# Dilated mixer, third group: rescheduling of the cross-group merge and of the transposes that follow it

A Trainium2 kernel in Tile, reviewed for correctness before it was run.

## The reference

~~~python
import math
import jax
import jax.numpy as jnp
from jax import lax
import numpy as np
D_MODEL = 1024
BATCH = 1
SEQ = 1024
DEPTH = 2
N_MIXERS = 2
N_MLA_LAYERS = (DEPTH + 1) // 2
N_DIL_LAYERS = DEPTH // 2
MLA_HEADS = 16
MLA_NOPE = 64
MLA_ROPE = 32
MLA_QK = MLA_NOPE + MLA_ROPE
MLA_V = 64
Q_LORA = 3 * D_MODEL // 8
KV_LORA = D_MODEL // 4
MLA_IN = Q_LORA + KV_LORA + MLA_ROPE
ROPE_THETA = 10000.0
Q_BLOCK = 128
DIL_GROUPS = ((128, 1), (512, 4), (2048, 16))
N_DIL_GROUPS = len(DIL_GROUPS)
DIL_HEADS = 16
DIL_HEAD_DIM = 64
DIL_IN = N_DIL_GROUPS * 3 * DIL_HEADS * DIL_HEAD_DIM
N_BUCKETS = 32
MAX_DISTANCE = 1024
D_FF = 4 * D_MODEL
N_MOD = 6
EPS = 1e-6
kernel_name = "hybrid_mla_dilated_encoder"
def rms_norm(x, g):
    xf = x.astype(jnp.float32)
    y = xf * lax.rsqrt(jnp.mean(xf * xf, axis=-1, keepdims=True) + EPS)
    return (y * g.astype(jnp.float32)).astype(x.dtype)
def rope(x, pos):
    half = x.shape[-1] // 2
    inv = 1.0 / (ROPE_THETA ** (jnp.arange(half, dtype=jnp.float32) / half))
    ang = pos.astype(jnp.float32)[..., None] * inv
    ang = ang.reshape(ang.shape[:2] + (1,) * (x.ndim - 3) + (half,))
    cos, sin = jnp.cos(ang), jnp.sin(ang)
    x1 = x[..., :half].astype(jnp.float32)
    x2 = x[..., half:].astype(jnp.float32)
    out = jnp.concatenate([x1 * cos - x2 * sin, x2 * cos + x1 * sin], axis=-1)
    return out.astype(x.dtype)
def t5_bucket(rel):
    nb = N_BUCKETS // 2
    max_exact = nb // 2
    ret = jnp.where(rel > 0, nb, 0)
    n = jnp.abs(rel)
    nf = jnp.maximum(n, 1).astype(jnp.float32)
    large = max_exact + (jnp.log(nf / max_exact) / math.log(MAX_DISTANCE / max_exact)
                         * (nb - max_exact)).astype(jnp.int32)
    large = jnp.minimum(large, nb - 1)
    return ret + jnp.where(n < max_exact, n, large)
def dense_attention(q, k, v, scale):
    B, S, H, Dk = q.shape
    nq = S // Q_BLOCK
    qb = jnp.moveaxis(q.reshape(B, nq, Q_BLOCK, H, Dk), 1, 0)
    def block(qi):
        s = jnp.einsum('bqhd,bkhd->bhqk', qi, k, preferred_element_type=jnp.float32) * scale
        p = jax.nn.softmax(s, axis=-1).astype(v.dtype)
        return jnp.einsum('bhqk,bkhd->bqhd', p, v)
    o = lax.map(block, qb)
    return jnp.moveaxis(o, 0, 1).reshape(B, S, H, v.shape[-1])
def mla_mixer(h, pos, w_in, g_qa, w_qb, g_kva, w_kvb, g_q, g_k, w_o):
    B, S, _ = h.shape
    proj = h @ w_in
    q_lat = proj[..., :Q_LORA]
    kv_lat = proj[..., Q_LORA:Q_LORA + KV_LORA]
    k_rope = rope(proj[..., Q_LORA + KV_LORA:], pos)
    q = (rms_norm(q_lat, g_qa) @ w_qb).reshape(B, S, MLA_HEADS, MLA_QK)
    kv = (rms_norm(kv_lat, g_kva) @ w_kvb).reshape(B, S, MLA_HEADS, MLA_NOPE + MLA_V)
    q = jnp.concatenate([q[..., :MLA_NOPE], rope(q[..., MLA_NOPE:], pos)], axis=-1)
    k = jnp.concatenate([kv[..., :MLA_NOPE],
                         jnp.broadcast_to(k_rope[:, :, None, :], (B, S, MLA_HEADS, MLA_ROPE))],
                        axis=-1)
    v = kv[..., MLA_NOPE:]
    q = rms_norm(q, g_q)
    k = rms_norm(k, g_k)
    o = dense_attention(q, k, v, MLA_QK ** -0.5)
    return o.reshape(B, S, MLA_HEADS * MLA_V) @ w_o
def _to_residues(t, dilation):
    B, S = t.shape[:2]
    L = S // dilation
    t = t.reshape((B, L, dilation) + t.shape[2:])
    t = jnp.moveaxis(t, 2, 1)
    return t.reshape((B * dilation, L) + t.shape[3:])
def _from_residues(t, batch, dilation):
    L = t.shape[1]
    t = t.reshape((batch, dilation, L) + t.shape[2:])
    t = jnp.moveaxis(t, 1, 2)
    return t.reshape((batch, L * dilation) + t.shape[3:])
def dilated_group(q, k, v, pos, bias_table, window, dilation):
    B, S, H, Dh = q.shape
    half = window // (2 * dilation)
    blk = half
    L = S // dilation
    nb = -(-L // blk)
    Lp = nb * blk
    padq = Lp - L
    N = B * dilation
    qr, kr, vr, pr = (_to_residues(t, dilation) for t in (q, k, v, pos))
    qb = jnp.pad(qr, ((0, 0), (0, padq), (0, 0), (0, 0))).reshape(N, nb, blk, H, Dh)
    def key_blocks(t):
        pad = [(0, 0), (blk, padq + blk)] + [(0, 0)] * (t.ndim - 2)
        t = jnp.pad(t, pad).reshape((N, nb + 2, blk) + t.shape[2:])
        return jnp.concatenate([t[:, :-2], t[:, 1:-1], t[:, 2:]], axis=2)
    kb, vb, pk = key_blocks(kr), key_blocks(vr), key_blocks(pr)
    pq = jnp.pad(pr, ((0, 0), (0, padq))).reshape(N, nb, blk)
    qi = jnp.arange(nb)[:, None] * blk + jnp.arange(blk)[None, :]
    ki = jnp.arange(nb)[:, None] * blk - blk + jnp.arange(3 * blk)[None, :]
    valid = ((ki[:, None, :] >= 0) & (ki[:, None, :] < L)
             & (jnp.abs(qi[:, :, None] - ki[:, None, :]) <= half))
    bucket = t5_bucket(pk[:, :, None, :] - pq[:, :, :, None])
    bias = jnp.moveaxis(bias_table[bucket], -1, 2).astype(jnp.float32)
    s = jnp.einsum('nbqhd,nbkhd->nbhqk', qb, kb,
                   preferred_element_type=jnp.float32) * (DIL_HEAD_DIM ** -0.5) + bias
    s = jnp.where(valid[None, :, None], s, -jnp.inf)
    lse = jax.nn.logsumexp(s, axis=-1)
    p = jnp.exp(s - lse[..., None]).astype(v.dtype)
    o = jnp.einsum('nbhqk,nbkhd->nbqhd', p, vb).reshape(N, Lp, H, Dh)[:, :L]
    lse = jnp.moveaxis(lse, 2, 3).reshape(N, Lp, H)[:, :L]
    return _from_residues(o, B, dilation), _from_residues(lse, B, dilation)
def dilated_mixer(h, pos, w_in, g_q, g_k, rel_bias, w_o):
    B, S, _ = h.shape
    proj = (h @ w_in).reshape(B, S, N_DIL_GROUPS, 3, DIL_HEADS, DIL_HEAD_DIM)
    outs, lses = [], []
    for gi, (window, dilation) in enumerate(DIL_GROUPS):
        q = rms_norm(proj[:, :, gi, 0], g_q[gi])
        k = rms_norm(proj[:, :, gi, 1], g_k[gi])
        v = proj[:, :, gi, 2]
        table = rel_bias[:, gi * DIL_HEADS:(gi + 1) * DIL_HEADS]
        o, lse = dilated_group(q, k, v, pos, table, window, dilation)
        outs.append(o)
        lses.append(lse)
    o_all = jnp.stack(outs, axis=0)
    wts = jax.nn.softmax(jnp.stack(lses, axis=0), axis=0)
    o = jnp.einsum('gbsh,gbshd->bshd', wts.astype(o_all.dtype), o_all)
    return o.reshape(B, S, DIL_HEADS * DIL_HEAD_DIM) @ w_o
def setup_inputs(seed: int = 0) -> dict:
    key = jax.random.key(seed)
    ks = jax.random.split(key, 24)
    f32 = jnp.float32
    nrm = lambda k, shape, s: jax.random.normal(k, shape, f32) * s
    gain = lambda k, shape: 1.0 + 0.05 * jax.random.normal(k, shape, f32)
    D = D_MODEL
    return {
        "x": nrm(ks[0], (BATCH, SEQ, D), 1.0),
        "c": nrm(ks[1], (BATCH, D), 1.0),
        "positions": jnp.broadcast_to(jnp.arange(SEQ, dtype=jnp.int32), (BATCH, SEQ)),
        "ada_w": nrm(ks[2], (DEPTH, D, N_MOD * D), 0.5 * D ** -0.5),
        "ada_b": nrm(ks[3], (DEPTH, N_MOD * D), 0.02),
        "norm_mix": gain(ks[4], (DEPTH, D)),
        "norm_mlp": gain(ks[5], (DEPTH, D)),
        "mlp_w1": nrm(ks[6], (DEPTH, D, D_FF), D ** -0.5),
        "mlp_w2": nrm(ks[7], (DEPTH, D_FF, D), D_FF ** -0.5),
        "mla_w_in": nrm(ks[8], (N_MLA_LAYERS, D, MLA_IN), D ** -0.5),
        "mla_g_qa": gain(ks[9], (N_MLA_LAYERS, Q_LORA)),
        "mla_w_qb": nrm(ks[10], (N_MLA_LAYERS, Q_LORA, MLA_HEADS * MLA_QK), Q_LORA ** -0.5),
        "mla_g_kva": gain(ks[11], (N_MLA_LAYERS, KV_LORA)),
        "mla_w_kvb": nrm(ks[12], (N_MLA_LAYERS, KV_LORA, MLA_HEADS * (MLA_NOPE + MLA_V)), KV_LORA ** -0.5),
        "mla_g_q": gain(ks[13], (N_MLA_LAYERS, MLA_QK)),
        "mla_g_k": gain(ks[14], (N_MLA_LAYERS, MLA_QK)),
        "mla_w_o": nrm(ks[15], (N_MLA_LAYERS, MLA_HEADS * MLA_V, D), (MLA_HEADS * MLA_V) ** -0.5),
        "dil_w_in": nrm(ks[16], (N_DIL_LAYERS, D, DIL_IN), D ** -0.5),
        "dil_g_q": gain(ks[17], (N_DIL_LAYERS, N_DIL_GROUPS, DIL_HEAD_DIM)),
        "dil_g_k": gain(ks[18], (N_DIL_LAYERS, N_DIL_GROUPS, DIL_HEAD_DIM)),
        "dil_w_o": nrm(ks[19], (N_DIL_LAYERS, DIL_HEADS * DIL_HEAD_DIM, D), (DIL_HEADS * DIL_HEAD_DIM) ** -0.5),
        "rel_bias": nrm(ks[20], (N_BUCKETS, N_DIL_GROUPS * DIL_HEADS), 0.3),
    }
def reference(x, c, positions, ada_w, ada_b, norm_mix, norm_mlp, mlp_w1, mlp_w2,
              mla_w_in, mla_g_qa, mla_w_qb, mla_g_kva, mla_w_kvb, mla_g_q, mla_g_k, mla_w_o,
              dil_w_in, dil_g_q, dil_g_k, dil_w_o, rel_bias):
    B, S, D = x.shape
    cond = jax.nn.silu(c)
    for i in range(DEPTH):
        mod = (cond @ ada_w[i] + ada_b[i]).reshape(B, N_MOD, D)
        shift1, scale1, gate1 = mod[:, 0, None, :], mod[:, 1, None, :], mod[:, 2, None, :]
        shift2, scale2, gate2 = mod[:, 3, None, :], mod[:, 4, None, :], mod[:, 5, None, :]
        h = rms_norm(x, norm_mix[i]) * (1 + scale1) + shift1
        j = i // N_MIXERS
        if i % N_MIXERS == 0:
            y = mla_mixer(h, positions, mla_w_in[j], mla_g_qa[j], mla_w_qb[j], mla_g_kva[j],
                          mla_w_kvb[j], mla_g_q[j], mla_g_k[j], mla_w_o[j])
        else:
            y = dilated_mixer(h, positions, dil_w_in[j], dil_g_q[j], dil_g_k[j], rel_bias, dil_w_o[j])
        x = x + gate1 * y
        h = rms_norm(x, norm_mlp[i]) * (1 + scale2) + shift2
        x = x + gate2 * (jnp.square(jax.nn.relu(h @ mlp_w1[i])) @ mlp_w2[i])
    return x
_drawn_inputs = setup_inputs
def setup_inputs(seed=0):
    import zlib
    import numpy as np
    out = dict(_drawn_inputs(seed))
    spreads = {}
    factors = {'norm_mix': 8.0,
     'mla_g_qa': 8.0,
     'mla_w_qb': 2.748,
     'mla_g_kva': 8.0,
     'mla_g_q': 8.0,
     'mla_g_k': 8.0,
     'dil_g_q': 8.0,
     'dil_g_k': 8.0,
     'rel_bias': 5.849}
    for name, (base, spread) in spreads.items():
        noise = np.random.default_rng([zlib.crc32(name.encode()), seed]).standard_normal(out[name].shape)
        drawn = base * np.exp(spread * noise) if base else spread * noise
        out[name] = jnp.asarray(drawn.astype(out[name].dtype))
    for name, factor in factors.items():
        out[name] = (out[name] * factor).astype(out[name].dtype)
    return out
~~~

## The kernel before

This version passed the check below.

Parts that the change does not touch are left out, as marked.

~~~python
import math
from contextlib import ExitStack
from fractions import Fraction
import concourse.bass as bass
import concourse.tile as tile
from concourse import mybir
from concourse.masks import make_identity
F32 = mybir.dt.float32
F32R = mybir.dt.float32r
F16 = mybir.dt.float16
BF16 = mybir.dt.bfloat16
I32 = mybir.dt.int32
AF = mybir.ActivationFunctionType
ALU = mybir.AluOpType
AX = mybir.AxisListType
PSUM = bass.MemoryType.PSUM
DRAM = bass.MemoryType.DRAM
P = 128
D = 1024
S = 1024
NT = 8
ND = 8
EPS = 1e-6
H = 16
QL, KL, NR = 384, 256, 32
QK = 96
FF = 4096
NEG = -1.0e30
ROPE_INV = [1.0, 0.5623413324356079, 0.3162277638912201, 0.17782793939113617, 0.10000000149011612,
# ... lines 30 to 32 left out
TURN = "0.15915494309189533576888376337251436203445964574045644874766734405889679763422653509011380276625308595607"
SIN = [6.283185307179272, -41.34170223990397, 81.60524914911338, -76.70584755192637, 42.058135154406145,
       -15.081487582176214, 3.6658800799569424]
class K:
    def __init__(self, ctx, tc, a, ng=29):
        self.ctx, self.tc, self.nc, self.a = ctx, tc, tc.nc, a
        nc = tc.nc
        self.cp = ctx.enter_context(tc.tile_pool(name="const", bufs=1))
        self.gp = ctx.enter_context(tc.tile_pool(name="gran", bufs=ng))
        self.tp = ctx.enter_context(tc.tile_pool(name="tmp", bufs=4))
        self.sp = ctx.enter_context(tc.tile_pool(name="small", bufs=4))
        nc.vector.memset(self.sp.tile([P, 32], F32, tag="pad", bufs=1, name="pad"), 0.0)
        self.dp = ctx.enter_context(tc.tile_pool(name="scratch", bufs=1, space=DRAM))
# ... lines 46 to 48 left out
    def aux(self, n):
        self.ax = ExitStack()
        self.ap = self.ax.enter_context(self.tc.tile_pool(name=self.nm("aux"), bufs=n, reuse_waits="tile"))
    def aux_end(self):
        self.ax.close()
    def X(self, name, shape=(P, 1024), dt=F32R):
        return self.ap.tile(list(shape), dt, tag="x", name=self.nm(name))
    def Z(self, name, shape=(P, 1024), dt=F32R):
        return (self.zp or self.ap).tile(list(shape), dt, tag="x", name=self.nm(name))
# ... lines 58 to 60 left out
    def G(self, name, shape=(P, 1024), dt=F32R):
        return self.gp.tile(list(shape), dt, tag="g", name=self.nm(name))
    def T(self, name, shape=(P, 512), dt=F32, tag="t2"):
        return self.tp.tile(list(shape), dt, tag=tag, name=self.nm(name))
    def sm(self, name, n, dt=F32, bufs=6):
        return self.sp.tile([P, n], dt, tag=f"s{n}", bufs=bufs, name=self.nm(name))
    def C(self, name, shape, dt=F32):
        return self.cp.tile(list(shape), dt, tag=name, name=name)
    def M(self, name, shape, dt=F32):
        return self.mp.tile(list(shape), dt, tag=name, name=name)
    def setup(self):
# ... lines 72 to 78 left out
        self.gates = self.dp.tile([4, 1024], F32, name="gates")
        self.onerow = self.dp.tile([1, S], F32, name="onerow")
# ... lines 81 to 125 left out
    def consts(self, psp):
        nc = self.nc
        ps = psp.tile([P, 512], F32, tag="b1", name=self.nm("psc"))
# ... lines 129 to 145 left out
    def ada_cols2(self, l, c, acc, psp, tag):
        ps = psp.tile([P, 512], F32, tag=tag, name=self.nm("psac"))
# ... lines 148 to 153 left out
    def pin_from(self, mark, engine=None):
        bb = self.nc.cur_bb.bb.instructions
        last = {}
        for n, i in enumerate(bb):
            prev, last[i.engine] = last.get(i.engine), i
            if n >= mark and prev is not None and engine in (None, i.engine):
                self.tc.add_manual_dep(i, prev.name, mybir.DependencyInfo(
# ... lines 161 to 177 left out
    def ada_end(self, l, s, acc, row, psp, tag):
        nc = self.nc
        PS = lambda: psp.tile([P, 512], F32, tag=tag, bufs={"m": 8, "t": 3}.get(tag), name=self.nm("psac"))
# ... lines 181 to 191 left out
    def ada_step(self, psp, tag, ahead=1):
        nc = self.nc
        store, self.ada_store = self.ada_store, None
        cur = self.ada_cur.pop(0) if len(self.ada_cur) == ahead or not self.ada_todo and self.ada_cur else None
        if self.ada_todo:
            l, s, j = self.ada_todo.pop(0)
# ... lines 198 to 250 left out
    def xT(self, xh, d, psp, tag):
        ps = psp.tile([P, 512], F32, tag=tag, bufs={"h": 2, "m": 8}.get(tag), name=self.nm("pst"))
# ... lines 253 to 279 left out
    def h_steps(self, xs, mods, alloc=None, halloc=None, pin=False, act=False, keep=None):
        Hh, at = self.h_at()
        xh = []
        steps = [lambda psp, tag: xh.extend(self.xhat(xs, alloc, pin, act))]
        for d in range(ND):
            steps.append(lambda psp, tag, d=d: self.h_store(Hh, d, self.xT(xh, d, psp, tag), mods(), act=act or pin and d % 2 == 0,
                                                            alloc=halloc, keep=keep))
        return at, steps
    def h_forms(self, xs0, xs1, mods, xalloc):
# ... lines 289 to 294 left out
        def form(name, src, pin=False):
            g = [self.G("hf", (P, 2, 512)) for _ in range(2)]
            nc.scalar.activation(g[0], src, AF.Copy)
            lo = nc.vector.tensor_tensor(g[1], src, g[0].bitcast(F32), op=ALU.subtract)
# ... lines 299 to 361 left out
    def rope_tables(self):
# ... lines 363 to 365 left out
        N = 128
# ... lines 367 to 384 left out
        for k in range(5):
# ... lines 386 to 388 left out
            for j, src in enumerate((a1, a2)):
                x = acc if k == 0 and j == 0 else pr
                tss(x, src, float(c), 1.0, op0=ALU.mult, op1=ALU.mult)
                frac(x)
# ... lines 393 to 416 left out
    def rope(self, eng, out, x, cos, sin, n, name):
        u, w, u2, w2 = (self.mp.tile([P, n, 16], F32, tag=f"rp{n}", bufs=4, name=self.nm(name + k))
# ... lines 419 to 437 left out
    def mla(self, xs, ada0, xs1, mods, tail):
        nc, a, tc = self.nc, self.a, self.tc
        LT = [[[], []], [[], []]]
# ... lines 441 to 444 left out
        gq = self.M("gq", [QK, 1])
        def heads_load(hf, i):
            if i < 3:
                return self.load(a["mla_w_qb"][0, i * P : (i + 1) * P, hf * 768 : (hf + 1) * 768], (P, 768), "wqr")
            return self.load(a["mla_w_kvb"][0, (i - 3) * P : (i - 2) * P, hf * 1024 : (hf + 1) * 1024], (P, 1024), "wkvr")
        def heads_split(i, raw):
            n, alloc = (768, 768, 768, 1024, 1024)[i], self.X if i < 4 else self.G
# ... lines 452 to 456 left out
        with tc.tile_pool(name="psA", bufs=2, space=PSUM, reuse_waits="tile") as psp:
# ... lines 458 to 467 left out
            B1 = lambda name: psp.tile([P, 512], F32, tag="b1", name=self.nm(name))
            Q = lambda name: psp.tile([P, 512], F32, tag="q", bufs=4, name=self.nm(name))
            def psums(t):
                if t % 2 == 0:
                    psums.kv = psp.tile([P, 2, 256], F32, tag="kv", name=self.nm("psin"))
                return Q("psin")[:, 0:416], psums.kv[:, t % 2, :]
            def project(pq, pkv, h, t, d):
                tl = slice((t % 4) * P, (t % 4 + 1) * P)
                for ps, o, n in ((pq, 0, 416), (pkv, 416, 256)):
                    hh, hl, wh, wl = h(0, d)[:, tl], h(1, d)[:, tl], wi[d][0][:, o : o + n], wi[d][1][:, o : o + n]
                    for k, (x, w) in enumerate(((hh, wh), (hh, wl), (hl, wh))):
                        self.pinned(nc.tensor.matmul(ps, x, w, start=d == 0 and k == 0 and (n == 416 or t % 2 == 0),
                                                     stop=d == ND - 1 and k == 2 and (n == 416 or t % 2 == 1)))
            def latent(pq, pkv, t):
                ms = self.sm("lms", 2)
# ... lines 483 to 568 left out
            for t in (4, 6):
                ps = [psums(t), psums(t + 1)]
                for d in range(ND):
                    if t == 4:
                        steps.pop(0)(psp, "b1")
                    if d > (1 if t == 4 else 4) and todo:
                        tp, m = todo.pop(0)
                        latents(tp, lats[tp], m, B1("pslt"))
                    for i in range(2):
                        project(*ps[i], at1, t + i, d)
                    if t == 6 and 0 < d < 6:
                        w0.append(heads_split(d - 1, hraw[d - 1]))
                lats.append([latent(*ps[i], t + i) for i in range(2)])
# ... lines 582 to 586 left out
        qkv = self.dp.tile([H, S, 256], F32, name="qkv")
        hw = [w0, []]
        heads, maxes = {}, {}
        md, ld, rd = (self.dp.tile([H, S], F32, name=x) for x in ("mrow", "lrow", "rrow"))
# ... lines 591 to 593 left out
        def prep(h, part, pt):
            hd = heads[h]
            if part == 0:
# ... lines 597 to 599 left out
                hd["v"] = self.mp.tile([P, 1040], F32R, tag="hv", bufs=3, name=self.nm("hv"))
# ... lines 601 to 636 left out
        with tc.tile_pool(name="psB", bufs=8, space=PSUM, reuse_waits="tile") as psp:
            B = lambda name: psp.tile([P, 512], F32, tag="b", name=self.nm(name))
            raw = None
            for hf in range(2):
                w = hw[hf]
                for t in range(NT):
                    ts = slice(t * P, (t + 1) * P)
# ... lines 644 to 677 left out
                    for b in range(2):
                        qr = st[b][:, :, 64:96]
                        self.rope(nc.gpsimd, qr, qr, *(self.cs[k][:, t : t + 1, :].broadcast_to([P, 4, 16])
                                                       for k in ("cos", "sin")), 4, "qr")
                        h0 = hf * 8 + b * 4
                        nc.sync.dma_start(out=qkv[h0 : h0 + 4, ts, :].rearrange("h t e -> t h e"), in_=st[b])
                    if hf == 0:
                        if t == 0:
                            latents(2, lats[2], 2, B("pslt"))
# ... lines 687 to 703 left out
        O = [[[None] * 4 for _ in range(2)] for _ in range(2)]
        oTd = self.dp.tile([4, 2, P, 2, 512], F32, name="moTd")
        OT = {}
        with tc.tile_pool(name="psC", bufs=2, space=PSUM, reuse_waits="tile") as psp:
            PT = lambda name: psp.tile([P, 512], F32, tag="t", bufs=3, name=self.nm(name))
            ps_av, ps_p = {}, {}
            def scores(n):
                h, kt = divmod(n, 8)
                hd = heads[h]
                ps = [psp.tile([P, 512], F32, tag="s", bufs=3, name=self.nm("pss")) for _ in range(2)]
# ... lines 714 to 725 left out
            def weights(n, ps):
                p, ph, pl = self.G("p", dt=F32), self.G("ph"), self.G("pl")
                for b in range(2):
                    nc.scalar.activation(p[:, b * 512 : (b + 1) * 512], ps[b], AF.Exp)
                self.split(ph, pl, p, nc.gpsimd if n % 2 and n < N - 12 else None)
                ps_p[n] = ph, pl
            def av(n):
                h, kt = divmod(n, 8)
                if kt == 0:
                    ps_av[h] = [psp.tile([P, 512], F32, tag="av", name=self.nm("pav")) for _ in range(2)]
# ... lines 736 to 791 left out
            N = 8 * H
# ... lines 793 to 850 left out
    def proj_res(self, O, order, wo, gate, xs, mods, xalloc, done, more, first=None):
        nc = self.nc
        with self.tc.tile_pool(name="psO", bufs=2 if first else 6, space=PSUM, reuse_waits="tile") as psp:
# ... lines 854 to 865 left out
            def Y():
                n = Y.n = Y.n + 1
                return (first if first and n % 6 < 4 else psp).tile([P, 512], F32, tag="y", name=self.nm("psy"))
# ... lines 869 to 910 left out
    def mlp7(self, l, early, R, steps, xd, out, more=(), nxt=None, keep=None):
        nc, a = self.nc, self.a
        NP = FF // 256
        tt = lambda o, x, y, op=ALU.add: nc.vector.tensor_tensor(o, x, y, op=op)
        uf = self.dp.tile([7, NP, P, 512], F32, name=f"uf{l}")
        UF = {n: i for i, n in enumerate(("L11", "S1", "L12", "L22", "S3", "S2", "S4"))}
        prod = [("L11", "R11"), ("L12", "R21"), ("S4", "R22"), ("L22", "T4"), ("S1", "T1"), ("S2", "T2"), ("S3", "T3")]
        order, order2 = ([prod[i - 1] for i in o] for o in ((1, 6, 2, 7, 5, 4, 3), (1, 6, 5, 2, 3, 7, 4)))
        with self.tc.tile_pool(name="psM", bufs=8, space=PSUM, reuse_waits="tile") as psp:
            M = lambda: psp.tile([P, 512], F32, tag="m", name=self.nm("psm"))
# ... lines 921 to 926 left out
            def w_sums(L, q):
                S = [self.X("ws", (P, 2, 4, P), F32) for _ in range(2)]
# ... lines 929 to 984 left out
            def d_form(i, g, ld):
# ... lines 986 to 988 left out
                def split(x):
                    r.extend(self.X("d" + k, (P, 2, 512)) for k in "hl")
                    self.split(*r[-2:], x)
                split(u)
# ... lines 993 to 1008 left out
            def down(ps, f, t, first, last):
                uh, ul, wh, wl = f
                ts = slice(t * P, (t + 1) * P)
                for k in range(2):
                    self.mm3(ps, uh[:, k, ts], ul[:, k, ts], wh[:, k, :], wl[:, k, :], first and k == 0, last and k == 1)
            Ls, eloads, eforms = early
            E = len(Ls)
# ... lines 1016 to 1021 left out
            N = len(seq)
# ... lines 1023 to 1025 left out
            def quarters(c, raws={}):
# ... lines 1027 to 1030 left out
                for n, x in q.items():
                    if not (c < E and n in ("L11", "L12")):
                        us[c].L[n] = x
                w_sums(us[c].L, q)
# ... lines 1035 to 1051 left out
            for c in range(NP):
                put(first[c] - 12, quarters, c)
                put(first[c] - 6, quarters, c)
                for i in range(7):
                    if not (c < E and i in (0, 2)):
                        put(at[(c, i)] - 4, form, c, i)
                put(at[(c, 6)] + 2, u_sums, us[c])
                put(at[(c, 6)] + 4, u_store, us[c], c)
                if l == 0 and 2 < c < NP:
                    put(at[(c, 4)], self.ada_step, psp, "m")
            for k in range(4):
# ... lines 1063 to 1087 left out
            def evict(i, t, ps):
                add = lambda o, v: tt(o, ps, at(V[v], t))
                new = {0: "S1", 1: "U2", 2: "U4", 5: "U3"}.get(i)
                if new and t == 0:
                    V[new] = quad("d" + new)
                if i == 0:
# ... lines 1094 to 1107 left out
            for n, (i, gr) in enumerate(dsteps):
                for f in more.pop(0) if more else ():
                    f(psp, "m")
                if n > 0 and n + 3 <= last:
                    ld[n + 3] = d_load(*dsteps[n + 3])
                for k in {0: (), last - 2: (last - 1, last), last - 1: (), last: ()}.get(n, (n + 1,)):
# ... lines 1114 to 1116 left out
                if gr == 0:
                    ps = [M() for _ in range(4)]
                if i in (3, 5) and gr < 4:
                    t = i * 2 - 6 + gr
                    xs[t] = self.load(xd[t * P : (t + 1) * P, :], (P, 1024), "x")
                if (i, gr) == (3, 4):
                    g = self.gate(l, 1)
                if (i, gr) == (5, 5) and nxt is not None:
                    h, hsteps = self.h_steps(xs[0:4], nxt, self.X, self.G, act=True, keep=keep)
                    hsteps.pop(0)(psp, "m")
                if h is not None and i == 6:
                    hsteps.pop(0)(psp, "m")
                if n == last - 1:
# ... lines 1130 to 1142 left out
    def bias_check(self, psp):
        nc, a = self.nc, self.a
        self.HS = P * 257
        self.bias = [self.dp.tile([9, H, self.HS], F32, name=f"bias{g}") for g in range(3)]
# ... lines 1147 to 1154 left out
        ps = psp.tile([P, 512], F32, tag="b1", name=self.nm("pse"))
# ... lines 1156 to 1159 left out
        ps = psp.tile([P, 512], F32, tag="b1", name=self.nm("psp"))
# ... lines 1161 to 1170 left out
    def bias_setup(self, bp, pos):
        nc, a = self.nc, self.a
        nc.sync.dma_start(out=pos, in_=a["positions"].broadcast_to([pos.partition_size(), S]))
        bnd = bp.tile([P, 2], F32, tag="bnd", name=self.nm("bnd"))
        nc.sync.dma_start(out=bnd, in_=a["bounds"][:, 0:2])
        tab = bp.tile([P, 48], F32, tag="tab", name=self.nm("tab"))
# ... lines 1177 to 1179 left out
        for k in range(3):
            tb = bp.tile([P, 48], BF16, tag=f"tab{k}", name=self.nm("tabp"))
# ... lines 1182 to 1192 left out
    def bias_even(self, bp, psp, tag):
# ... lines 1194 to 1218 left out
        for g in range(3):
            ps = psp.tile([P, 512], F32, tag=tag, bufs=8, name=self.nm("psb"))
# ... lines 1221 to 1223 left out
            V = bp.tile([P, 257], F32, tag=f"bv{g}", name=self.nm("bv"))
# ... lines 1225 to 1227 left out
            f2 = self.bias[g][8] if g < 2 else self.dp.tile([H, self.HS], F32, name="f2")
# ... lines 1229 to 1241 left out
    def bias_any(self):
        nc, a, tc = self.nc, self.a, self.tc
        with tc.If(self.even == 0):
            with tc.tile_pool(name="gen", bufs=2) as gp, tc.tile_pool(name="gen1", bufs=1) as g1, \
                    tc.tile_pool(name="genp", bufs=3, space=PSUM) as psp:
                pos, bnd, parts = self.bias_setup(g1, g1.tile([P, S], I32, name="gpos"))
                msk = g1.tile([P, 2, 256], F32, name="msk")
                nc.sync.dma_start(out=msk, in_=a["bounds"][:, 2:514].rearrange("p (a b) -> p a b", a=2))
                for g, dil in enumerate((1, 4, 16)):
                    PAD = 256
                    pk = g1.tile([P, PAD + S + 512], I32, name=f"pk{g}", tag="pk")
# ... lines 1253 to 1257 left out
                    for k in range(3):
                        dm = g1.tile([P, H, 4], BF16, name=f"dm{g}{k}", tag=f"dm{k}")
# ... lines 1260 to 1264 left out
                    for t in range(NT):
# ... lines 1266 to 1275 left out
                        for j0 in range(64, 192, 32) if g == 2 else range(0, 256, 32):
                            dl = gp.tile([P, 8, P], I32, name=self.nm("gd"), tag="gd")
# ... lines 1278 to 1287 left out
                            fd = gp.tile([P, 8, P], F32, name=self.nm("gf"), tag="gf")
                            ft = gp.tile([P, 8, P], F32, name=self.nm("gt"), tag="gt")
                            X = gp.tile([P, 8, P], BF16, name=self.nm("gx"), tag="gx")
                            self.onehot(bnd, X, dl, fd, ft)
                            ps = psp.tile([P, 8, H, 4], F32, tag="b1", name=self.nm("psg"))
# ... lines 1293 to 1296 left out
                            bt = gp.tile([P, H, 8, 4], F32, name=self.nm("gb"), tag="gb")
# ... lines 1298 to 1337 left out
    def dil_v(self, xs, mods, at0, keep, w11, f11, vd):
# ... lines 1339 to 1343 left out
        hd = self.dp.tile([2, P, 2, 512], F32, name="h21")
        h0 = at0.tiles
        L = {f"L1{j + 1}": [[h0[k][2 * j + p] for k in range(2)] for p in range(2)] for j in range(2)}
        W = {(0, "11"): w11}
        F = {0: f11}
        V = {}
# ... lines 1350 to 1398 left out
        A, S = {}, {}
# ... lines 1400 to 1429 left out
        with self.tc.tile_pool(name="psV", bufs=8, space=PSUM, reuse_waits="tile") as psp:
# ... lines 1431 to 1435 left out
            for n, (g, i) in enumerate(seq):
# ... lines 1437 to 1440 left out
                elif i == 5:
                    load(g, "22")
                    if g < 2:
                        load(g + 1, "11")
                elif i == 6 and g < 2:
                    load(g + 1, "21")
                    load(g + 1, "12")
# ... lines 1448 to 1460 left out
                ps = [psp.tile([P, 512], F32, tag="m", name=self.nm("psv")) for _ in range(4)]
                l, f = L[prod[i][0]], F.pop(n)
                for d in range(4):
                    if n == 0 and d in (2, 3):
                        h_chunks(xh, 2 * d - 4, psp)
                    for t in range(4):
# ... lines 1467 to 1488 left out
    def dil(self, at0, at1, tail, wqk, vd):
        nc, a, tc = self.nc, self.a, self.tc
        ctx = ExitStack()
        mkp = lambda name, bufs: ctx.enter_context(tc.tile_pool(name=name, bufs=bufs, reuse_waits="tile"))
        dpool = mkp("dil", 2)
        banks = ExitStack()
        psp = [banks.enter_context(tc.tile_pool(name="psD", bufs=8, space=PSUM, reuse_waits="tile"))]
        D_ = lambda name, shape, dt, bufs: dpool.tile(list(shape), dt, tag=name, bufs=bufs, name=self.nm(name))
        PS = lambda name, dt=F32: psp[0].tile([P, 512], dt, tag="b", name=self.nm(name))
        gain = dpool.tile([P, 3, 64], F32, name="dgain", bufs=1)
# ... lines 1499 to 1502 left out
        stat = dpool.tile([P, 3, 8, 2, H], F32, name="stat", bufs=1)
        Ud = self.dp.tile([8, S, 2, P], F32, name="U")
        oTd = self.dp.tile([6, 2, P, 2, 512], F32, name="oTd")
        Sd = [self.dp.tile([S, 2 * H], F32, name=f"S{g}") for g in range(2)]
        ln14 = dpool.tile([P, 1], F32, name="ln14", bufs=1)
# ... lines 1508 to 1625 left out
            n = len(pairs)
            g = pairs[0][0]["g"]
            m = 4 * P * (1 if g == 2 else 2)
            flat = lambda x: x.rearrange("p i c -> p (i c)")[:, 0 : n * m]
            parts = lambda x: flat(x).rearrange("p (i k c) -> p i k c", i=n, k=2)
            if pe:
                pT = D_("pT", (P, 2, 8 * P), F16, 2)
                ps = PS("pspt")
                for i, (u, t) in enumerate(pairs):
                    p = scores(u, t, pss, i)
                    for e in range(2):
                        nc.tensor.transpose(ps[:, (2 * i + e) * P : (2 * i + e + 1) * P], p[:, e], self.ident)
                x = ps[:, 0 : n * 2 * P].rearrange("p (i c) -> p i c", i=n)
                nc.scalar.activation(parts(pT)[:, :, 0], x, AF.Copy)
                nc.vector.tensor_tensor(parts(pT)[:, :, 1], x, parts(pT)[:, :, 0], op=ALU.subtract)
            else:
                ph, pT = (D_(x, (P, 2, 8 * P), F16, 2) for x in ("ph", "pT"))
                for i, (u, t) in enumerate(pairs):
                    p = scores(u, t, pss, i)
                    hi, lo = (parts(ph)[:, i, k].rearrange("p (h c) -> p h c", h=2) for k in range(2))
                    nc.scalar.activation(hi, p, AF.Copy)
                    (nc.gpsimd if i or g == 2 else nc.vector).tensor_tensor(lo, p, hi, op=ALU.subtract)
                nc.sync.dma_start_transpose(out=flat(pT).rearrange("p (b q) -> p b q", q=P), in_=flat(ph))
            return [(u, t, parts(pT)[:, i]) for i, (u, t) in enumerate(pairs)]
        def av(u, t, pT):
            g, pr = u["g"], u["pr"]
            n = 1 if g == 2 else 2
            ps = PS("psav")
            for e in range(2):
                for b in range(n):
                    v = u["V"][t + b][:, (2 * pr + e) % 4, :]
                    o = ps[:, e * 192 : (e + 1) * 192]
                    c = slice((n * e + b) * P, (n * e + b + 1) * P)
                    nc.tensor.matmul(o, pT[:, 0, c], v, start=b == 0, stop=False)
                    nc.tensor.matmul(o[:, 0:128], pT[:, 1, c], v[:, 0:128], start=False, stop=b == n - 1)
            nc.vector.tensor_reduce(u["U"][:, t, :].rearrange("p (e d) -> p e d", e=2),
                                    ps[:, 0:384].rearrange("p (e k d) -> p e d k", e=2, k=3), op=ALU.add, axis=AX.X)
            if t == 7:
                finish(u)
            elif t == 3 and (g, pr) == (2, 7):
                last(u, 0)
        O = [[[None] * 4 for _ in range(2)] for _ in range(2)]
        merged = []
        def finish(u):
            g, pr = u["g"], u["pr"]
            U = u["U"]
            if g < 2:
                dst = Ud[pr, :, g, :]
                if g == 0:
                    nc.sync.dma_start(out=dst.rearrange("(t p) e -> p t e", p=P), in_=U)
                else:
                    v = dst.rearrange("(l p r) e -> p r l e", r=4, p=P)
                    for l in range(2):
                        nc.sync.dma_start(out=v[:, :, l, :], in_=U[:, l::2, :])
                if pr == 7:
                    sv = stat[:, g].rearrange("p t k h -> p t (k h)")
                    if g == 0:
                        nc.sync.dma_start(out=Sd[g].rearrange("(t p) e -> p t e", p=P), in_=sv)
                    else:
                        v = Sd[g].rearrange("(l p r) e -> p r l e", r=4, p=P)
                        for l in range(2):
                            nc.sync.dma_start(out=v[:, :, l, :], in_=sv[:, l::2, :])
                return
            if pr == 0:
                for k in range(2):
                    v = Sd[k].rearrange("(l t r) e -> r l t e", t=8, r=2)
                    for i in range(2):
                        nc.sync.dma_start(out=stat[64 * i : 64 * i + 64, k].rearrange("p t k h -> p t (k h)"), in_=v[i])
            if pr < 7:
                f = factors(pr, 0, 8)
                for hf in range(2):
                    merge(u, hf, f[:, :, 4 * hf : 4 * hf + 4])
                merged.append((u, u["at"], (0, 1)))
            else:
                last(u, 1)
        def factors(pr, t0, n):
            hs = slice(2 * pr, 2 * pr + 2)
            v = lambda x: x.rearrange("p (t h) -> p t h", h=2)
            v3 = lambda x: x.rearrange("p (g t h) -> p g t h", g=3, h=2)
            b3 = lambda x: v(x).unsqueeze(1).broadcast_to([P, 3, n, 2])
            m, l = (stat[:, :, t0 : t0 + n, k, hs] for k in range(2))
            M, den = (self.sm(x, 16)[:, 0 : 2 * n] for x in ("mgm", "mgd"))
            f, w = (self.sm(x, 48, bufs=4)[:, 0 : 6 * n] for x in ("mgf", "mgw"))
            nc.vector.tensor_reduce(v(M), m.rearrange("p g t h -> p t h g"), op=ALU.max, axis=AX.X)
            nc.vector.tensor_tensor(v3(f), m, b3(M), op=ALU.subtract)
            nc.scalar.activation(f, f, AF.Exp)
            nc.vector.tensor_tensor(v3(w), v3(f), l, op=ALU.mult)
            nc.vector.tensor_reduce(v(den), v3(w).rearrange("p g t h -> p t h g"), op=ALU.add, axis=AX.X)
            nc.vector.reciprocal(den, den)
            nc.vector.tensor_tensor(v3(f), v3(f), b3(den), op=ALU.mult)
            return v3(f)
        def merge(u, hf, f):
            U = u["U"][:, 4 * hf : 4 * hf + 4, :]
            x = u["um"][hf]
            heads = lambda y: y.rearrange("p t (h e) -> p t h e", h=2)
            for k, y in ((2, U), (1, x[:, :, 1]), (0, x[:, :, 0])):
                y4 = heads(y)
                nc.vector.tensor_tensor(y4, y4, f[:, k].unsqueeze(3).broadcast_to([P, 4, 2, 64]), op=ALU.mult)
                if k < 2:
                    nc.vector.tensor_tensor(U, U, y, op=ALU.add)
        def last(u, hf):
            merge(u, hf, factors(u["pr"], 4 * hf, 4))
            merged.append((u, u["at"], (hf,)))
        def emit(u, ths):
            pr = u["pr"]
            if pr == 6:
                for k in range(2):
                    for th in range(2):
                        O[k][th][3] = self.G(f"oT{k}", (P, 2, 512))
            for th in ths:
                ps = PS("psot")
                for i in range(4):
                    nc.tensor.transpose(ps[:, i * P : (i + 1) * P], u["U"][:, 4 * th + i, :], self.ident)
                if pr >= 6:
                    self.split(O[0][th][3][:, pr - 6, :], O[1][th][3][:, pr - 6, :], ps)
                else:
                    s_ = self.G("oT", (P, 2, 512))
                    self.split(s_[:, 0, :], s_[:, 1, :], ps)
                    nc.scalar.dma_start(out=oTd[pr, th], in_=s_.bitcast(F32))
        def um(u, hfs):
            u.setdefault("um", [])
            v = Ud[u["pr"]].rearrange("(l t r) k e -> r l t (k e)", t=8, r=2)
            for hf in hfs:
                x = self.G("um", (P, 4, 2, P), F32)
                for i in range(2):
                    nc.scalar.dma_start(out=x[64 * i : 64 * i + 64].rearrange("p t k e -> p t (k e)"), in_=v[i][:, 4 * hf : 4 * hf + 4, :])
                u["um"].append(x)
        steps = []
        for g in range(3):
            steps += [("qk", g, pr, tp) for pr in range(8) for tp in range(4)] + [None] * (1 if g < 2 else 6)
        loads, wts = {}, {}
        mark = len(nc.cur_bb.bb.instructions)
        end = max(n for n, x in enumerate(steps) if x is not None)
        firsts = {n: s for n, s in enumerate(steps) if s is not None and s[3] == 0}
        def fetch(n):
            if n in firsts:
                loads[n] = self.dil_weights(*firsts[n][1:3], eng=nc.scalar)
        def fetch_split(n):
            if n in firsts:
                wts[firsts[n][0:3]] = loads.pop(n)()
        vtodo, VSs = {}, {}
        for n, (_, g, pr, _) in firsts.items():
            if pr % 2 == 0:
                VS = VSs[(g, pr // 2)] = {}
                VS["load"] = lambda g=g, c=pr // 2, VS=VS: VS.update(raws=v_load(g, c))
                vtodo.setdefault(n - 4, []).append(VS["load"])
                for t in range(0, 9 if g < 2 else 8, 2):
                    vtodo.setdefault(n - 2 + t // 2, []).append(lambda t=t, VS=VS: v_parts(VS["raws"], VS, t))
                vtodo.setdefault(n - 2 + t // 2, []).append(lambda VS=VS: VS.pop("raws"))
        h = [at0, at1]
        HT = [at0.tiles, at1.tiles]
# ... lines 1777 to 1798 left out
                            nc.gpsimd.tensor_scalar(o_, i_, 1.0, 1.0, op0=ALU.mult, op1=ALU.mult)
        permute.n = 0
        perms = []
        units = {}
        transposed, scored, ready, carry, stacking, stk, late = [], [], [], [], None, [], []
        src = lambda pp, i, th: oTd[2 * pp : 2 * pp + 2, th, :, i, :].rearrange("r p f -> p r f")
        wts[("qk", 0, 0)] = wqk
        for n in sorted(vtodo):
            if n < 0:
                for f in vtodo.pop(n):
                    f()
        for n, step in enumerate(steps):
            fetch(n + 2)
            for f in vtodo.pop(n, ()):
                f()
            if step is None and perms:
                while perms:
                    permute(*perms.pop(0))
                HT = new
                h = [(lambda k, d, t=t: t[k][d // 2][:, d % 2, :]) for t in HT]
            if step is not None and n + 1 < len(steps) and steps[n + 1] is None and step[1] < 2:
                new = [[[], []], [[], []]]
                perms = [(step[1] + 1, dp, k) for dp in range(4) for k in range(2)]
                for _ in range(2):
                    permute(*perms.pop(0))
            w = None
            if step is not None:
                kind, g, pr, tp = step
                w = wts[(kind, g, pr)]
                if tp == 0:
                    units[(g, pr)] = {"g": g, "pr": pr, "q": {}, "V": VSs[(g, pr // 2)],
                                      "k": D_("kT", (P, 2, S + 512), F32R, 2), "U": self.G("U", (P, 8, P), F32)}
                u = units[(g, pr)]
            fetch_split(n + 1)
            transposed, scored = scored, attend(ready, n > end) if ready else []
            for u_, t_, _ in scored:
                if u_["g"] == 2:
                    if u_["pr"] < 7:
                        if t_ == 7:
                            um(u_, (0, 1))
                    elif t_ in (1, 5):
                        um(u_, (t_ // 4,))
            if step is not None:
                ps = PS("psproj")
                project(h, w, ps, 0, 2 * tp)
            ready, carry = carry, []
            stk.append(stacking)
            if len(stk) > 1:
                x = stk.pop(0)
                if x is not None:
                    stacks(*x)
                    u_, tp_ = x[:2]
                    if u_["g"] == 2:
                        ready = ready + [(u_, 2 * tp_), (u_, 2 * tp_ + 1)]
                    else:
                        ready = ready + ([(u_, 2 * tp_ - 1), (u_, 2 * tp_)] if tp_ else [(u_, 0)])
                        carry = [(u_, 7)] if tp_ == 3 else []
            if step is not None:
                project(h, w, ps, 1, 2 * tp + 1)
                if step[1:3] == (2, 7):
                    tail(tp)
            late, merged[:] = late + merged, []
            while late and (step is None or late[0][1] < n):
                u_, _, ths = late.pop(0)
                emit(u_, ths)
            for x in transposed:
                x[0]["at"] = n
                av(*x)
            stacking = None
            if step is not None:
                stacking = (u, tp, qkstep(u, tp, ps))
                if n == end:
                    self.pin_from(mark, mybir.EngineType.PE)
                    banks.close()
                    first = banks.enter_context(tc.tile_pool(name="psY", bufs=4, space=PSUM, reuse_waits="tile"))
                    psp[0] = ctx.enter_context(tc.tile_pool(name="psT", bufs=4, space=PSUM, reuse_waits="tile"))
                    for pp in range(3):
                        self.reload(O, src, pp, 0, nc.sync)
        ctx.close()
        for pp in range(3):
            self.reload(O, src, pp, 1, nc.sync)
        return O, first, banks
def program(tc, a):
    nc = tc.nc
    with ExitStack() as ctx:
# ... lines 1884 to 1886 left out
        with tc.tile_pool(name="ps0", bufs=2, space=PSUM, reuse_waits="tile") as psp:
# ... lines 1888 to 1896 left out
        k.mp = mctx.enter_context(tc.tile_pool(name="mla", bufs=1))
# ... lines 1898 to 1903 left out
        for i in range(4):
            at(113 + 2 * i, lambda i=i: raws.update({i: k.wo_raw(a["mla_w_o"][0], 0, i)}))
            at(117 + 2 * i, lambda i=i: wo[0].append(k.wo_form(raws.pop(i))))
        at(119, lambda: xs.extend(k.load(xrow(t), (P, 1024), "x", alloc=k.X) for t in range(4)))
        O, oTd = k.mla(xs0, ada0, xs1, mods(0, 0), tail)
        mctx.close()
        zctx = ExitStack()
        k.zp = zctx.enter_context(tc.tile_pool(name="ada", bufs=3, reuse_waits="tile"))
# ... lines 1912 to 1919 left out
        xm = [k.dp.tile([S, D], F32, name=f"xm{l}") for l in range(2)]
# ... lines 1921 to 1930 left out
        xd = k.dp.tile([S, D], F32, name="xd")
        k.ada_start([(0, 5)] + [(1, s) for s in (1, 0)])
        with tc.tile_pool(name="bias", bufs=1) as bp:
# ... lines 1934 to 1940 left out
            def bias_step(psp, tag):
                if not bias:
                    bias.append(k.bias_even(bp, psp, tag))
                writes.extend(next(bias[0]) or ())
            for n in (8, 13):
                fill[n].append(bias_step)
# ... lines 1947 to 1958 left out
        vd = k.dp.tile([3, S, D], F32, name="v")
# ... lines 1960 to 1964 left out
        def tail(tp):
# ... lines 1966 to 1969 left out
            if tp == 3:
                got["gate"] = k.gate(1, 0)
                wo[0].extend(k.wo_load(a["dil_w_o"][0], 0, dp) for dp in range(2, 4))
        O, first, banks = k.dil(at, at1, tail, wqk, vd)
        k.aux(20)
# ... lines 1975 to 1989 left out
_INS = ["x", "c", "positions", "ada_w", "ada_b", "norm_mix", "norm_mlp", "mlp_w1", "mlp_w2", "mla_w_in", "mla_g_qa",
# ... lines 1991 to 2008 left out
def kernel(**inputs):
# ... lines 2010 to 2014 left out
    for name in _INS + ["bounds"]:
        v = np.ascontiguousarray(inputs[name]) if name != "bounds" else shape_constants()
        arrays[f"in_{name}"] = v
        aps[name] = nc.dram_tensor(f"in_{name}", v.shape, mybir.dt.from_np(v.dtype), kind="ExternalInput").ap()
    out = nc.dram_tensor("out_0", (1, S, D), F32, kind="ExternalOutput").ap()
# ... lines 2020 to 2025 left out
~~~

## The change

When a head pair of the third dilated group finishes, the softmax factors for all eight tiles and both half merges used to be issued in one burst at the end of that step. The new version queues the two halves in `merging` and handles one per later step, each with its own four-tile `factors` call. Each half is then transposed and stored on its own, so the Vector and PE work is spread over several steps. `emit` allocates the last `O` tiles only when it handles the first half of pair 6.

~~~diff
--- before.py
+++ after.py
@@ -1664,9 +1664,9 @@
                 finish(u)
             elif t == 3 and (g, pr) == (2, 7):
                 last(u, 0)
         O = [[[None] * 4 for _ in range(2)] for _ in range(2)]
-        merged = []
+        merged, merging = [], []
         def finish(u):
             g, pr = u["g"], u["pr"]
             U = u["U"]
             if g < 2:
@@ -1691,12 +1691,9 @@
                     v = Sd[k].rearrange("(l t r) e -> r l t e", t=8, r=2)
                     for i in range(2):
                         nc.sync.dma_start(out=stat[64 * i : 64 * i + 64, k].rearrange("p t k h -> p t (k h)"), in_=v[i])
             if pr < 7:
-                f = factors(pr, 0, 8)
-                for hf in range(2):
-                    merge(u, hf, f[:, :, 4 * hf : 4 * hf + 4])
-                merged.append((u, u["at"], (0, 1)))
+                merging.extend((u, hf) for hf in range(2))
             else:
                 last(u, 1)
         def factors(pr, t0, n):
             hs = slice(2 * pr, 2 * pr + 2)
@@ -1727,9 +1724,9 @@
             merge(u, hf, factors(u["pr"], 4 * hf, 4))
             merged.append((u, u["at"], (hf,)))
         def emit(u, ths):
             pr = u["pr"]
-            if pr == 6:
+            if pr == 6 and 0 in ths:
                 for k in range(2):
                     for th in range(2):
                         O[k][th][3] = self.G(f"oT{k}", (P, 2, 512))
             for th in ths:
@@ -1837,8 +1834,12 @@
                         if t_ == 7:
                             um(u_, (0, 1))
                     elif t_ in (1, 5):
                         um(u_, (t_ // 4,))
+            if merging:
+                u_, hf = merging.pop(0)
+                merge(u_, hf, factors(u_["pr"], 4 * hf, 4))
+                merged.append((u_, n, (hf,)))
             if step is not None:
                 ps = PS("psproj")
                 project(h, w, ps, 0, 2 * tp)
             ready, carry = carry, []
~~~

## The check

The check is the build for the chip, then a run in the instruction-level simulator with its race detector on. The run must end, and the outputs must be finite and agree with the reference within bounds. The ways it can end:

A. it passes
B. a data race: two accesses to the same memory (SBUF, PSUM or DRAM) that nothing orders, a PSUM bank conflict among them
C. a semaphore race: a wait that different increments can meet, or an increment or clear that is not ordered with a wait and can change what the wait sees
D. deadlock or hang: instructions wait on each other for ever, whether the build finds the cycle, the simulator stops, or the run times out
E. NaN or inf turns up in an output or on the way
F. wrong values: finite, but they differ from the reference by more than the check allows
G. a read of memory that was never written or still holds another tile's data, or an access out of bounds
H. the build refuses the kernel: no space, an operand or instruction that the hardware rules do not allow, or a check of the builder such as low-precision accumulation
I. the chip stops the program with an error

## The review, before the run

**Step arithmetic.** `steps` has 33 + 33 + 38 = 104 entries. Group 2 runs at n = 66..97, so `end` = 97, followed by six `None` steps, 98..103. A projection at step m is stacked at m+2, attended at m+3 and goes through `av` at m+4. Pair `pr` therefore reaches `finish` at step 73+4·pr.

For `pr` < 7 the two halves are popped at 74+4·pr and 75+4·pr. Because of `late[0][1] < n`, they are emitted at 75+4·pr and 76+4·pr. Two items arrive every four steps and one is popped per step, so the queue drains. Pair 6 finishes at 97 and is popped at 98 and 99. Both are `None` steps, so each half is emitted in the step that merges it. Nothing remains in `merging` at 103.

**Order of pairs 6 and 7 on `O[k][th][3]`.** `emit(6,(0,))` runs at 98 and allocates all four tiles. `emit(6,(1,))` runs at 99, skips allocation through `0 in ths`, and writes the th = 1 tiles. `last(u7,0)` comes from `av` at 99 and is emitted at 100. `last(u7,1)` comes at 101 and is emitted at 102. Pair 7 never finds `None`, and no tile is replaced after being written.

**`oTd` write against reload.** `self.reload(O, src, pp, 0, nc.sync)` is issued at the end of step 97 and reads pairs 0..5. Pair 5 finishes at 93, merges at 94 and 95, and is stored at 95 and 96. Every store precedes its reload in code, so Tile sees a RAW dependency and no unwritten DRAM is read.

**`stat`.** The reload of groups 0 and 1 from `Sd` is still issued in `finish` of pair 0 (step 73), before the first `factors` (step 74). Meanwhile `scores` writes other head columns for pair pr+1. Safe.

**Shapes.** With n = 4, `mgm`/`mgd` use 8 of 16 columns and `mgf`/`mgw` use 24 of 48. `v3` gives [P,3,4,2], and `f[:, k].unsqueeze(3)` matches [P,4,2,64]. `last` already used this form. `emit` for `th` reads `U[:, 4*th+i]`, exactly the half that `merge(u, hf, ...)` wrote.

**Numerics.** The arithmetic per element is unchanged; only the batching differs.

**Small tiles.** Tag `s48` has 4 buffers. Each call takes two, and both are dead after the merge that follows. Tag `s16` is similar.

**Slots of tag "g" (least trusted place).** `U(pr)` now lives until 76+4·pr, while `U(pr+1)` is first written at 74+4·pr. Two `U` tiles overlap where there used to be one. For `pr` < 6 the `um` pair is held one or two steps longer, but is consumed before the next pair's `um` at 76+4·pr.

- Known holders are 16 `HT` tiles, 2 `U` and 2 `um`. The weights may add 4 plus 2 raw, and V raws perhaps 2, since their allocators are not shown. That is about 28 of the default 29.
- The old peak, at the weight split, has one `U` and two `um`. It still does at step 77+4·pr, because `U(pr)` is gone by then.
- A wait should also resolve. `um` is freed by a merge that needs no new "g" tile. `U(pr)` is freed by transposes into PSUM, not by the later `oT` allocation. Weights are freed by projections.
- At 94..97 the `tail` loads join in. The `HT` tiles are freed by the step 97 projections, which need no later "g" tile.

**PSUM and pinned PE order.** Up to step 97, PE follows code order through `pin_from`. `emit` now takes one `psot` at each of two steps instead of two at one step. Each needs only an earlier merge. A `psot` waiting on `oT` holds one bank of eight. After 97, `psT` has four banks and the new order again takes one `psot` per step. No cycle was found.

**Races.** All accesses go through Tile tiles, and the change adds no manual synchronisation.

**Names.** `merging` and `merged` are only mutated through closures. The new `hf` and `u_` in the loop are read immediately, and the nested functions have their own.

Chances: A 90, B 1, C 0.5, D 4.5, E 0.5, F 1.5, G 1, H 0.9, I 0.1.

Forecast: A

## The result

The version passed the check.

## An earlier try

An earlier version of this change read memory that it had not written, or went out of bounds:

~~~text
RuntimeError: Attempt to read data for sbuf tensor oT0_6623_34542 (id: 4898) accessed memory that's potentially conflicting with
  - hTp_5732_29776 (line 62, 
~~~

From that version to this one:

~~~diff
--- before.py
+++ after.py
@@ -1719,19 +1719,19 @@
                 y4 = heads(y)
                 nc.vector.tensor_tensor(y4, y4, f[:, k].unsqueeze(3).broadcast_to([P, 4, 2, 64]), op=ALU.mult)
                 if k < 2:
                     nc.vector.tensor_tensor(U, U, y, op=ALU.add)
         def last(u, hf):
             merge(u, hf, factors(u["pr"], 4 * hf, 4))
             merged.append((u, u["at"], (hf,)))
         def emit(u, ths):
             pr = u["pr"]
-            if pr == 6:
+            if pr == 6 and 0 in ths:
                 for k in range(2):
                     for th in range(2):
                         O[k][th][3] = self.G(f"oT{k}", (P, 2, 512))
             for th in ths:
                 ps = PS("psot")
                 for i in range(4):
                     nc.tensor.transpose(ps[:, i * P : (i + 1) * P], u["U"][:, 4 * th + i, :], self.ident)
                 if pr >= 6:
                     self.split(O[0][th][3][:, pr - 6, :], O[1][th][3][:, pr - 6, :], ps)
~~~

## Which parts matter

Each of these was run through the same check:

- the change without its part at lines 1695 to 1698 (from `f = factors(pr, 0, 8)`) of the kernel before: passed the check
- the change without its part at lines 1731 to 1731 (from `if pr == 6:`) of the kernel before: read memory that it had not written, or went out of bounds ("RuntimeError: Attempt to read data for sbuf tensor oT0_6623_34542 (id: 4898) accessed memory that's potentially conflicting with /   - hTp_5732_29776 (line 62, ")

## Why

**The late `O` tiles.** This is the place the runs decide. The merge of pair 6 now reaches `emit` in two calls, one per half, where one call with `(0, 1)` came before. By the step count, pair 6 finishes at step 97 and its halves are popped at 98 and 99. Both are `None` steps, so `late and (step is None or ...)` emits each half at once: `emit(u, (0,))`, then `emit(u, (1,))`.

The line `if pr == 6 and 0 in ths:` lets only the first call allocate `O[k][th][3]`. The halves leave the queue in order, because `merging.extend((u, hf) for hf in range(2))` puts half 0 first and `pop(0)` takes it first. Pair 7 reaches `merged` at steps 99 and 101, so its halves are emitted at 100 and 102, when all four tiles exist. Each tile then gets slice 0 from pair 6 and slice 1 from pair 7.

**The slip that breaks it.** The earlier try, and the run without the part at line 1731, kept `if pr == 6:`. Both failed with the same message.

- The first call writes slice 0 of the two th = 0 tiles.
- The second call replaces all four entries of `O[k][th][3]` and writes slice 0 of the th = 1 tiles only.
- Pair 7 later writes slice 1 of every new tile.
- Slice 0 of the new th = 0 tiles is therefore never written, and the data of the first call sits in tiles that nothing refers to.

A reader of the whole tile then meets bytes of the slot's earlier owner. The message fits: the tensor is `oT0_6623_34542`, which is the name pattern `f"oT{k}"` with k = 0, and the bytes conflict with `hTp_5732_29776`. The reader itself is in lines left out, presumably the output projection.

**The guard and the split belong together.** The run without the part at lines 1695 to 1698 keeps the old burst and passed. There `ths` is `(0, 1)`, which contains 0, and `merging` stays empty. So the guard is harmless with the old schedule and necessary with the new one.

**The DRAM round trip through `oTd`.** Pair 5 finishes at step 93, merges at 94 and 95, and stores at 95 and 96. The reload with argument 0 (taken as th = 0, since `reload` is left out) is issued at the end of step 97 and the one with argument 1 after the loop. The stores come first in code, so Tile orders the reads behind them. A delay that pushed pair 5's th = 0 store past that reload would make the reload read unwritten DRAM (not run).

**Factors and statistics.** `factors(u_["pr"], 4 * hf, 4)` computes the same values per element as the eight-tile call, and `last` already used the four-tile form. The copy of `Sd` into `stat` stays in `finish` of pair 0 at step 73, one step before the first queued `factors`. Moving it behind the first pop would merge against stale statistics (not run).

**The queue.** Two halves arrive every four steps and one leaves per step. The last leaves at 99 and the loop ends at 103, so no half is dropped.

**What is not settled.** The full count of tag "g" slots depends on allocations in left-out lines. The passing run shows that the build found no deadlock over slots, but not how many slots were spare. Nothing shown tells whether the new schedule is faster.

## On a chip

The order of accesses rests on Tile's dependencies in the code, and no run on a chip is shown. The check looks for PSUM bank conflicts, but in the simulator: by the Trainium skill's page on PSUM the hardware does not arbitrate two engines on one bank and quadrant but raises an error, so the separation of PE writes from the reads of `psot` in `split` must also hold under real timing.

## The review in hindsight

The forecast was right. The deciding step was the paragraph on pairs 6 and 7: "`emit(6,(1,))` runs at 99, skips allocation through `0 in ths`, and writes the th = 1 tiles." It counted both calls and pair 7's arrival, and concluded that "no tile is replaced after being written". The run without the guard failed on an `oT0` tile, which fits exactly that replacement.

The step arithmetic (`finish` at 73+4·pr, pops at 74+4·pr and 75+4·pr) follows from the printed loop.

The slots of tag "g" were called the least trusted place, which was fair: the total depends on left-out lines, and the review itself marked it with "may" and "perhaps". The one line shown by a run to be fatal when omitted was the guard. The review closed it, but did not say what would happen without it.

## What to carry to other kernels

When one call that handles several parts is split into a call per part, look in the callee for anything that must happen once: allocations, resets, first-time copies. Guard it by the part that is sure to come first, and check in the queue's order that this part does come first. A tile handle replaced between two partial writes can leave part of the new tile unwritten; here the simulator reported it as a conflict with another tile's data, not at the line that replaced the handle.
